# A change to a kernel

A Trainium2 kernel in raw Bass. Each change is traced through the code before it is run; then its result is given, and at the end why.

## The inputs

From the reference program:

~~~python
D_MODEL = 1024
BATCH = 1
SEQ = 2048
DEPTH = 1
DEC_BATCH = 8
DEC_SEQ = 16
PAST_LEN = 2048
CHUNK = 64
HEAD_DIM = 64
A_HEADS = 6
A_KV_HEADS = 2
A_GROUP = A_HEADS // A_KV_HEADS
WINDOW = 128
W_CHUNKS = WINDOW // CHUNK
B_HEADS = 6
B_CONV = 4
C_HEADS = 4
SB_BLOCK = 128
A_Q = A_HEADS * HEAD_DIM
A_KV = A_KV_HEADS * HEAD_DIM
B_W = B_HEADS * HEAD_DIM
C_W = C_HEADS * HEAD_DIM
MIX_W = A_Q + B_W + C_W
B_CONV_CH = 3 * B_W
IN_SIZES = (A_Q, A_KV, A_KV, B_CONV_CH, B_W, B_HEADS, B_HEADS, C_W, C_W, C_W)
IN_W = sum(IN_SIZES)
IN_SPLITS = tuple(sum(IN_SIZES[:i + 1]) for i in range(len(IN_SIZES) - 1))
D_FF = 2816
FFN_CONV = 3
N_MOD = 6
ALPHA = (2 * DEPTH) ** 0.25
BETA_INIT = (8 * DEPTH) ** -0.25
LN_EPS = 1e-5
RMS_EPS = 1e-6
NEG = -1e30
F32 = jnp.float32
kernel_name = "hybrid_streaming_encoder_step"
~~~

The reference program's inputs, by name, type and shape:

~~~text
x_prompt: float32 [1, 2048, 1024]
x_sample: float32 [8, 16, 1024]
c_prompt: float32 [1, 1024]
c_sample: float32 [8, 1024]
cache_a_k: float32 [1, 8, 128, 2, 64]
cache_a_v: float32 [1, 8, 128, 2, 64]
state_b_conv: float32 [1, 8, 3, 1152]
state_b_ssm: float32 [1, 8, 6, 64, 64]
cache_c_k: float32 [1, 8, 2048, 4, 64]
cache_c_v: float32 [1, 8, 2048, 4, 64]
state_ffn_conv: float32 [1, 8, 2, 2816]
ln_in_g: float32 [1024]
ln_in_b: float32 [1024]
w_ada: float32 [1, 1024, 6144]
b_ada: float32 [1, 6144]
w_in: float32 [1, 1024, 2956]
a_sinks: float32 [1, 6]
b_conv_w: float32 [1, 4, 1152]
b_a_log: float32 [1, 6]
b_dt_bias: float32 [1, 6]
b_norm_w: float32 [1, 64]
w_out: float32 [1, 1024, 1024]
ln1_g: float32 [1, 1024]
ln1_b: float32 [1, 1024]
w_gate: float32 [1, 1024, 2816]
w_up: float32 [1, 1024, 2816]
ffn_conv_w: float32 [1, 3, 2816]
w_down: float32 [1, 2816, 1024]
ln2_g: float32 [1, 1024]
ln2_b: float32 [1, 1024]
~~~

## The kernel

This version passes the check below. Parts that the changes do not touch are left out, as marked.

~~~python
from contextlib import ExitStack
import numpy as np
import concourse.bass as bass
from concourse import mybir
F32 = mybir.dt.float32
F32R = mybir.dt.float32r
BF16 = mybir.dt.bfloat16
ALU = mybir.AluOpType
ACT = mybir.ActivationFunctionType
AX = mybir.AxisListType
P = 128
D = 1024
DC = D // P
SEQ = 2048
DEC_B, DEC_T = 8, 16
TOKENS = SEQ + DEC_B * DEC_T
# ... lines 17 to 21 left out
C_HEADS = 4
# ... lines 23 to 25 left out
D_FF = 2816
FC = D_FF // P
# ... lines 28 to 35 left out
GROUP = 512
# ... lines 37 to 42 left out
CONV_CHUNKS = CONV_CH // P
QKT_AQ, QKT_AK, QKT_CQ, QKT_CK, QKT_N = 0, 3, 4, 6, 8
def signals(nc, ctx, stage, names):
    handles = {n: nc.alloc_semaphore(f"{stage}_{n}") for n in names.split()}
    ctx.callback(nc.clear_and_free_semaphores, list(handles.values()))
    return handles
# ... lines 49 to 82 left out
def stage_front(nc, K, IN, OUT, S):
    FT, RAW, SPLIT, ADA = 3, 4, 3, 5
    FG = FT * P
    FGROUPS = (TOKENS // P + FT - 1) // FT
    LAST = FGROUPS - 1
    HIST = B_CONV - 1
    HR = DEC_B * HIST
    NL = HIST + HR
    TAIL = DEC_B * (HIST + DEC_T)
    QKS = (QKT_CK, QKT_CK + 1, QKT_AK, QKT_CQ, QKT_CQ + 1, 0, 1, 2)
    FEATS = CONV_CHUNKS + len(QKS)
    UNITS = FEATS + DC
# ... lines 95 to 109 left out
    with ExitStack() as ctx:
        ctx.callback(nc.all_engine_barrier)
        sb = lambda name, shape: ctx.enter_context(nc.sbuf_tensor(name, shape, F32))
# ... lines 113 to 122 left out
        conv = sb("conv_sum", [P, 3, FG])
# ... lines 124 to 132 left out
        last_raw = sb("conv_last_raw", [P, CONV_CHUNKS, NL])
# ... lines 134 to 153 left out
        w_loaded = [signal(nc, ctx, "front", f"w_loaded{r}") for r in range(RAW)]
# ... lines 155 to 162 left out
        def _(sp):
# ... lines 164 to 176 left out
            def load_unit(u):
# ... lines 178 to 180 left out
                if i >= FEATS:
                    k = i - FEATS
                    at = 0
# ... lines 184 to 199 left out
            def store_feature(g, i):
                at = slice(g * FG, g * FG + tiles_of(g) * P)
# ... lines 202 to 214 left out
            def store_rows(g):
                tiles = tiles_of(g)
                at = slice(g * FG, g * FG + tiles * P)
# ... lines 218 to 267 left out
        def _(pool):
# ... lines 269 to 298 left out
        def _(pe):
# ... lines 300 to 366 left out
            for g in range(FGROUPS):
# ... lines 368 to 370 left out
                for i in range(UNITS):
# ... lines 372 to 374 left out
                    if i < FEATS:
# ... lines 376 to 380 left out
                        for k in range(DC):
                            cols = slice(k * P, (k + 1) * P)
# ... lines 383 to 388 left out
                    else:
# ... lines 390 to 397 left out
                        for t in range(tiles):
                            for j, (c0, c1) in enumerate(((0, FIRST_W), (FIRST_W, TOK_W))):
                                out = ps_B[:, 2 * t + j, 0:c1 - c0]
                                at = slice(t * P, (t + 1) * P)
# ... lines 402 to 441 left out
        def _(act):
# ... lines 443 to 477 left out
            for g in range(FGROUPS):
                tokens = tiles_of(g) * P
                own = tokens if g < LAST else tokens - P
                for i in range(UNITS):
# ... lines 482 to 485 left out
                    if i < FEATS:
                        src = ps_F[:, (g * FEATS + i) % 2, 0:tokens]
# ... lines 488 to 519 left out
        def _(dve):
# ... lines 521 to 575 left out
            def add_gate(n, half):
# ... lines 577 to 579 left out
                at = slice(half * 512, half * 512 + 512)
# ... lines 581 to 639 left out
            for kind in (1, 4):
                at = slice(kind * DC, (kind + 1) * DC)
# ... lines 642 to 701 left out
def early_mix(nc, ctx, carried):
    tensors = {"w_chunk": [P, DC, D], "mixT": [P, 2, DC, P]}
    early = {n: carried.enter_context(nc.sbuf_tensor(f"early_{n}", shape, F32)) for n, shape in tensors.items()}
# ... lines 705 to 707 left out
def stage_mix_out(nc, K, early, IN, S):
    TILES = TOKENS // P
    w_chunk, mixT, w_loaded, mix_loaded = (early[n] for n in ("w_chunk", "mixT", "w_loaded", "mix_loaded"))
    with ExitStack() as ctx:
        ctx.callback(nc.all_engine_barrier)
        sb = lambda name, shape: ctx.enter_context(nc.sbuf_tensor(name, shape, F32))
# ... lines 714 to 729 left out
        x_loaded, x1_stored, hT_stored = (
# ... lines 731 to 741 left out
        def first(n):
# ... lines 743 to 746 left out
        def _(sp):
# ... lines 748 to 756 left out
        def _(pool):
# ... lines 758 to 771 left out
        def _(pe):
            pe.sem_inc(s["out_done"], 2)
            pe.sem_inc(s["hT_ps"], 2)
            def project(n, slot, first=False):
# ... lines 776 to 779 left out
                for half, k in visits:
                        cols = slice(half * 512, half * 512 + 512)
# ... lines 782 to 801 left out
        def _(act):
# ... lines 803 to 819 left out
            def body(n, slot, uses, sample):
# ... lines 821 to 836 left out
                at = bass.ds(n * P, P)
# ... lines 838 to 843 left out
        def _(dve):
# ... lines 845 to 847 left out
            def low_of_mix(n, slot):
                dve.wait_ge(s["mix_high_ready"], n + 1)
                dve.tensor_tensor(flat(mix_low, slot), flat(mixT, slot), flat(mix_high, slot).bitcast(F32),
                                  ALU.subtract).then_inc(s["mix_split"], 1)
            low_of_mix(0, 0)
            for k in range(DC):
                dve.wait_ge(s["w_high_ready"], k + 1)
                dve.tensor_tensor(w_low[:, k, :], w_chunk[:, k, :], w_high[:, k, :].bitcast(F32),
                                  ALU.subtract).then_inc(s["w_split"], 1)
            low_of_mix(1, 1)
            dve.wait_ge(s["lnrow_loaded"], 32)
            def body(n, slot, uses, sample):
# ... lines 860 to 863 left out
                dve.wait_ge(x_loaded[slot], uses * 16 + 16)
# ... lines 865 to 873 left out
                dve.tensor_tensor(x[:, slot], x[:, slot], ln_b[:], ALU.add).then_inc(s["x1_ready"], 1)
# ... lines 875 to 882 left out
def modulate_samples(dve, hT, ps_T, modT, kind):
    split = lambda a, k: a[:, k, 0:P].rearrange("p (b t) -> p b t", b=DEC_B)
    by_sequence = lambda j, k: modT[:, j, k, 1:].unsqueeze(2).to_broadcast([P, DEC_B, DEC_T])
    for k in range(DC):
        dve.tensor_tensor(split(hT, k), split(ps_T, k), by_sequence(kind + 1, k), ALU.mult)
    dve.drain()
# ... lines 889 to 895 stand in the diff
    NMAX = max(n for _, n in PIECES)
    PAIRS = FC // 2
    PER = 2 * PAIRS
    UNITS = len(PIECES) * PER
    PRODUCTS, HALF_K = 7, DC // 2
    M5, M2, M3, M4, M1, M6, M7 = range(PRODUCTS)
    LOW_OF = {M5: 1, M2: 1, M3: 2, M4: 2, M1: 3, M6: 4, M7: 4}
    BANK_OF = {M5: 0, M2: 1, M3: 2, M4: 3, M1: 4, M6: 2, M7: 3}
    assert 2 * sum(n for _, n in PIECES) == TOKENS
    with ExitStack() as ctx:
        ctx.callback(nc.all_engine_barrier)
# ... lines 907 to 914 stand in the diff
        x_high, x_low = (sb_r(f"up_x_{n}", [P, PRODUCTS, HALF_K, NMAX]) for n in ("high", "low"))
        post = sb("up_post", [P, 2 * (HIST + 2 * NMAX) + 8 * NMAX])
        raw = post[:, 0:2 * (HIST + 2 * NMAX)].rearrange("p (f t) -> p f t", f=2)
        conv = post[:, 2 * (HIST + 2 * NMAX):2 * HIST + 8 * NMAX].rearrange("p (f t) -> p f t", f=2)
        up = post[:, 2 * HIST + 8 * NMAX:2 * HIST + 12 * NMAX].rearrange("p (f t) -> p f t", f=2)
        rows = post[:, 0:D_FF]
        taps = sb("ffn_taps", [P, FC, FFN_CONV])
        hist = sb("ffn_hist", [P, FC, HIST])
        raw_s = sb("gate_raw_samples", [P, 2, DEC_B, HIST + DEC_T])
# ... lines 924 to 930 stand in the diff
        block = ctx.enter_context(nc.Block())
        def piece_of(u):
            return u // PER
        def pair_of(u):
            return u // 2
# ... lines 936 to 938 left out
        def is_up(u):
            return u % 2 == 1
# ... lines 941 to 944 left out
        def last_piece(g):
            return g // PAIRS == len(PIECES) - 1
        def x_part(p, k, t):
            n = PIECES[p][1]
            return x_raw[:, k * HALF_K:(k + 1) * HALF_K, t * n:(t + 1) * n]
        def x_operand(p, i):
            n = PIECES[p][1]
            if i in (M3, M4):
                return x_sum[:, i - M3, :, 0:n]
# ... lines 954 to 963 stand in the diff
            n = PIECES[piece_of(u)][1]
# ... lines 965 to 980 stand in the diff
                t0, n = PIECES[p]
                for k in (1, 0):
                    ks = slice(k * HALF_K, (k + 1) * HALF_K)
                    sp.dma_start(x_raw[:, ks, 0:2 * n], S["h2T"][ks, :, t0:t0 + 2 * n].rearrange("k p t -> p k t")
# ... lines 985 to 991 stand in the diff
            load_x(0)
            load_w(1)
            for u in range(UNITS):
                if u + 2 < UNITS:
                    load_w(u + 2)
                if u and not is_up(u):
                    store_hidden(pair_of(u) - 1)
                if u % PER == 2 and piece_of(u) + 1 < len(PIECES):
                    load_x(piece_of(u) + 1)
            store_hidden(pair_of(UNITS - 1))
            sp.wait_ge(s["hidden_stored"], 16 * len(PIECES) * PAIRS)
        @block.gpsimd
        def _(pool):
            pool.dma_start(rows[0:FFN_CONV, :], IN["ffn_conv_w"][0]).then_inc(s["rows_loaded"], 16)
# ... lines 1006 to 1031 stand in the diff
                k, t = (0, 1) if i == M6 else (1, 0)
                pool.tensor_tensor(x_part(p, k, t), x_part(p, k, 0), x_part(p, k, 1), ALU.add).then_inc(s["x_sums_ready"], 1)
            def x_diagonal(p):
                pool.wait_ge(s["x_low_ready"], PRODUCTS * p + M2 + 1)
                pool.drain()
                pool.tensor_tensor(x_part(p, 0, 0), x_part(p, 0, 0), x_part(p, 1, 1), ALU.add).then_inc(s["x_sums_ready"], 1)
            def history(g):
# ... lines 1039 to 1041 left out
                pool.tensor_copy(raw[:, :, 0:HIST], hist[:, channels(g)]).then_inc(s["hist_ready"], 1)
            def sample_rows(g, u):
                pool.wait_ge(s["added"], 6 * (u - 1) + 5)
                if g:
                    pool.wait_ge(s["conv_done"], 2 * g)
                own, n = own_of(g // PAIRS), PIECES[g // PAIRS][1]
                pool.drain()
                pool.tensor_copy(raw_s[:, :, :, 0:HIST], hist_s[:, channels(g)].rearrange("p f (b t) -> p f b t", b=DEC_B))
                for f in range(2):
                    last = pool.tensor_copy(raw_s[:, f, :, HIST:], raw[:, f, HIST + own:HIST + 2 * n].rearrange(
                        "p (b t) -> p b t", b=DEC_B))
                last.then_inc(s["samples_ready"], 1)
            def save(g, u):
                pool.wait_ge(s["added"], 6 * (u - 1) + 5)
                own = own_of(g // PAIRS)
                if not last_piece(g):
                    pool.tensor_copy(hist[:, channels(g)], raw[:, :, own:own + HIST]).then_inc(s["saved"], 1)
                    return
                pool.drain()
# ... lines 1061 to 1098 stand in the diff
                    if u % PER in (11, 13):
# ... lines 1100 to 1106 stand in the diff
            for c in range(FC):
                pe.transpose(ps[:, 0, c * FFN_CONV:(c + 1) * FFN_CONV], rows[0:FFN_CONV, c * P:(c + 1) * P],
                             K["ident"][0:FFN_CONV, 0:FFN_CONV])
                last = pe.transpose(ps[:, 1, c * HR:(c + 1) * HR], rows[32:32 + HR, c * P:(c + 1) * P],
                                    K["ident"][32:32 + HR, 32:32 + HR])
            last.then_inc(s["taps_ps"], 1)
            pe.wait_ge(s["taps_ready"], 1)
            for u in range(UNITS):
                p = piece_of(u)
                n = PIECES[p][1]
                for i in range(PRODUCTS):
                    pe.wait_ge(s["low_ready"], 4 * u + LOW_OF[i])
                    if u % PER == 0:
                        pe.wait_ge(s["x_low_ready"], PRODUCTS * p + i + 1)
                    if u and i == M5:
                        pe.wait_ge(s["copied"], 2 * (u - 1) + 1)
                    if u and i == M2:
                        pe.wait_ge(s["copied"], 2 * (u - 1) + 2)
                    if u and i == M3:
                        pe.wait_ge(s["added"], 6 * (u - 1) + 4)
                    if u and i == M4:
                        pe.wait_ge(s["added"], 6 * (u - 1) + 6)
                    if i == M6:
                        pe.wait_ge(s["added"], 6 * u + 1)
                    if i == M7:
                        pe.wait_ge(s["added"], 6 * u + 2)
                    out = ps[:, BANK_OF[i], 0:n]
                    for k in range(HALF_K):
                        cols = slice(k * P, (k + 1) * P)
                        pe.matmul(out, w_high[:, i, cols], x_high[:, i, k, 0:n], start=(k == 0 and i not in (M6, M7)),
                                  stop=False, skip_group_check=True)
                        pe.matmul(out, w_high[:, i, cols], x_low[:, i, k, 0:n], start=False, stop=False,
                                  skip_group_check=True)
                        last = pe.matmul(out, w_low[:, i, cols], x_high[:, i, k, 0:n], start=False,
                                         stop=(k == HALF_K - 1), skip_group_check=True)
                    last.then_inc(s["product_done"], 1)
# ... lines 1143 to 1152 stand in the diff
            def x_rounded(p, i):
                n = PIECES[p][1]
                if i in (M5, M2):
                    act.wait_ge(s["x_loaded"], 32 * (p + 1))
                else:
                    act.wait_ge(s["x_sums_ready"], 5 * p + {M3: 1, M4: 2, M6: 3, M7: 4, M1: 5}[i])
                if p:
                    act.wait_ge(s["product_done"], PRODUCTS * (PER * p - 1) + i + 1)
                act.activation(x_high[:, i, :, 0:n], x_operand(p, i), ACT.Identity).then_inc(s["x_high_ready"], 1)
            def first_tap(g, f):
                u, own = 2 * g, own_of(g // PAIRS)
# ... lines 1164 to 1170 stand in the diff
            def silu(g):
                n = PIECES[g // PAIRS][1]
                for i, f in enumerate((1, 0)):
                    act.wait_ge(s["conv_done"], 2 * g + i + 1)
                    act.activation(conv[:, f, 0:2 * n], conv[:, f, 0:2 * n], ACT.Silu).then_inc(s["silu_done"], 1)
            def keep(u, i):
                n = PIECES[piece_of(u)][1]
                act.wait_ge(s["product_done"], PRODUCTS * u + i + 1)
                if u:
                    act.wait_ge(s["added"], 6 * (u - 1) + (3 if i == M5 else 4))
                act.activation((m5 if i == M5 else m2)[:, 0:n], ps[:, BANK_OF[i], 0:n], ACT.Identity
                               ).then_inc(s["copied"], 1)
# ... lines 1183 to 1192 left out
            act.wait_ge(s["taps_ready"], 1)
            for u in range(UNITS):
                g, p, ahead, ends = pair_of(u), piece_of(u), u + 1 < UNITS, ends_piece(u)
# ... lines 1196 to 1223 left out
        def _(dve):
            dve.wait_ge(s["taps_ps"], 1)
            dve.tensor_copy(taps[:].rearrange("p c t -> p (c t)"), ps[:, 0, 0:FC * FFN_CONV])
            dve.tensor_copy(hist_s.rearrange("p c t -> p (c t)"), ps[:, 1, 0:FC * HR]).then_inc(s["taps_ready"], 1)
            def low(u, batch):
# ... lines 1229 to 1234 stand in the diff
                dve.tensor_tensor(x_low[:, i, :, 0:n], x_operand(p, i), x_high[:, i, :, 0:n].bitcast(F32), ALU.subtract
                                  ).then_inc(s["x_low_ready"], 1)
            def product(u, i):
                dve.wait_ge(s["product_done"], PRODUCTS * u + i + 1)
                return ps[:, BANK_OF[i], 0:PIECES[piece_of(u)][1]]
            def add(out, a, b, op=ALU.add):
                dve.tensor_tensor(out, a, b, op).then_inc(s["added"], 1)
            def width(u, part):
                return part[:, 0:PIECES[piece_of(u)][1]]
            def first_late(u):
                dve.wait_ge(s["copied"], 2 * u + 1)
                g = pair_of(u)
                if is_up(u):
                    if g:
# ... lines 1249 to 1266 stand in the diff
                p = g // PAIRS
                own, n = own_of(p), PIECES[p][1]
                if last_piece(g):
                    dve.wait_ge(s["samples_ready"], g - (len(PIECES) - 1) * PAIRS + 1)
                for i, f in enumerate((1, 0)):
# ... lines 1272 to 1276 left out
                    for j in range(1, FFN_CONV):
# ... lines 1278 to 1281 left out
                        last = dve.scalar_tensor_tensor(conv[:, f, 0:own], raw[:, f, j:j + own], taps[:, c, j:j + 1],
                                                        conv[:, f, 0:own], ALU.mult, ALU.add)
                    last.then_inc(s["conv_done"], 1)
            low(0, 1)
            x_rest(0, M5)
            x_rest(0, M2)
# ... lines 1288 to 1293 stand in the diff
            x_rest(0, M7)
            for u in range(UNITS):
                g, p, ahead, ends = pair_of(u), piece_of(u), u + 1 < UNITS, ends_piece(u)
# ... lines 1297 to 1302 stand in the diff
                if ends:
# ... lines 1304 to 1309 stand in the diff
                    x_rest(p + 1, M3)
                diagonal_part(u)
                if ends:
                    x_rest(p + 1, M4)
                if ahead:
                    low(u + 1, 2)
                second_late(u)
                if ends:
                    x_rest(p + 1, M1)
                if ahead:
                    low(u + 1, 3)
                if ends:
# ... lines 1322 to 1333 stand in the diff
    with ExitStack() as ctx:
        ctx.callback(nc.all_engine_barrier)
        sb = lambda name, shape: ctx.enter_context(nc.sbuf_tensor(name, shape, F32))
        sb_r = lambda name, shape: ctx.enter_context(nc.sbuf_tensor(name, shape, F32R))
        wd, hid = sb("w_down_ring", [P, RING, 512]), sb("hidden_ring", [P, RING, FG])
# ... lines 1339 to 1351 left out
        x_loaded = [signal(nc, ctx, "down", f"x_loaded{b}") for b in range(2)]
        block = ctx.enter_context(nc.Block())
        @block.sync
        def _(sp):
            for n in range(FGROUPS * STEPS):
                it, j = n // STEPS, n % STEPS
                half, c, r = j // FC, j % FC, n % RING
                if n >= RING:
                    sp.wait_ge(s["wd_split"], n - RING + 1)
                    sp.wait_ge(s["hidden_split"], n - RING + 1)
# ... lines 1362 to 1365 left out
        def _(pool):
            def load_x(it):
                if it >= 2:
                    pool.wait_ge(s["y_stored"], 16 * (it - 1))
                pool.dma_start(x[:, it % 2, 0:TILES_OF[it]], S["x1"][BEFORE[it] * P:BEFORE[it + 1] * P, :].rearrange(
                    "(t p) d -> p t d", p=P)).then_inc(x_loaded[it % 2], 16)
# ... lines 1372 to 1404 left out
        def _(pe):
# ... lines 1406 to 1431 left out
        def _(act):
# ... lines 1433 to 1450 left out
        def _(dve):
            def split_step(n):
# ... lines 1453 to 1458 left out
                dve.tensor_tensor(act_low[:, n % SPLIT, 0:tokens], hid[:, r, 0:tokens],
                                  act_high[:, n % SPLIT, 0:tokens].bitcast(F32), ALU.subtract).then_inc(s["hidden_split"], 1)
            def copy_down(it, half, t):
                tiles, final = TILES_OF[it], it == FGROUPS - 1
                cols = slice(half * 512, half * 512 + 512)
                if t < tiles - 1:
                    dve.wait_ge(s["down_done"], 2 * (BEFORE[it] - it) + half * (tiles - 1) + t + 1)
                else:
                    dve.wait_ge(s["step_done"], it * STEPS + (half + 1) * FC)
                if half == 0 and t == 0:
                    dve.wait_ge(x_loaded[it % 2], 16 * (it // 2 + 1))
# ... lines 1470 to 1515 left out
                copy_down(final, 1, t)
                token_stats(final, t)
            for t in range(tiles):
# ... lines 1519 to 1525 stand in the diff
    SC = HD ** -0.5
    CACHE_AT, ROWS_AT = 3, 5
    with ExitStack() as ctx:
        ctx.callback(nc.all_engine_barrier)
        sb = lambda name, shape: ctx.enter_context(nc.sbuf_tensor(name, shape, F32))
# ... lines 1531 to 1562 left out
        def _(sp):
            for i in range(PIECES):
                at, tiles = slice(i * PIECE, (i + 1) * PIECE), slice(i * PER, (i + 1) * PER)
                sp.dma_start(kT[:, at], S["qkT"][QKT_AK, :, at]).then_inc(loaded[i], 16)
                sp.dma_start(qT[:, :, at], S["qkT"][QKT_AQ:QKT_AK, :, at].rearrange("g p t -> p g t")).then_inc(loaded[i], 16)
                if i == 0:
                    sp.dma_start(v_late[C:P, 0, :], S["av"][0:C, :]).then_inc(loaded[i], 16)
                sp.dma_start(v_rows[:, tiles], S["av"][at, :].rearrange("(n p) d -> p n d", p=P)).then_inc(loaded[i], 16)
# ... lines 1571 to 1581 left out
            sp.dma_start(rows(OUT["p_a_v"])[0], S["av"][SEQ - WINDOW:SEQ, :]).then_inc(s["moved"], 16)
# ... lines 1583 to 1587 left out
            def store(i):
                at = slice(i * PIECE, (i + 1) * PIECE)
                sp.wait_ge(s["mix_copied"], (i + 1) * PER)
                sp.dma_start(S["mixT"][0:G, :, at].rearrange("g p t -> p g t"), mix[:, :, at]).then_inc(s["mix_stored"], 16)
            store(0)
            sp.wait_ge(s["rows_ready"], 1)
            sp.dma_start(rows(OUT["p_a_k"])[0], ak_rows[:, 0]).then_inc(s["moved"], 16)
            for b in range(DEC_B):
                sp.dma_start(rows(OUT["s_a_k"])[b, keep:, :], ak_rows[b * DEC_T:(b + 1) * DEC_T, 1]).then_inc(s["moved"], 16)
# ... lines 1597 to 1601 left out
            sp.wait_ge(s["mix_stored"], 16 * (PIECES + 1))
        @block.gpsimd
        def _(pool):
# ... lines 1605 to 1610 left out
            pool.wait_ge(s["blank_ready"], 1)
            for h in range(A_HEADS):
                v, g = h // G, h % G
# ... lines 1614 to 1619 stand in the diff
                if t % PER == 0:
                    pe.wait_ge(loaded[t // PER], 80 if t == 0 else 64)
                if t == 0:
# ... lines 1623 to 1625 left out
                for g in range(G):
                    for c in range(2):
                        q0, k0 = t * P + c * C, (t - 1) * P + c * C
                        first = max(0, -k0)
# ... lines 1630 to 1679 left out
            def turn_rows():
                pe.wait_ge(s["s_loaded"], 48)
                pe.wait_ge(loaded[PIECES - 1], 64)
# ... lines 1683 to 1735 left out
        def _(act):
# ... lines 1737 to 1784 left out
        def _(dve):
# ... lines 1786 to 1868 left out
def early_stick(nc, ctx, carried):
    shapes = {"cqT": [P, 2, GROUP], "ckT": [P, 2, GROUP], "cv_rows": [P, GT, C_HEADS * HD], "cv_step": [P, GT, C_HEADS * HD]}
    first = {n: carried.enter_context(nc.sbuf_tensor(f"{n}_first", shape, F32)) for n, shape in shapes.items()}
    first["loaded"] = signal(nc, ctx, "early", "qkv_loaded_first")
    return first
def stage_stick(nc, K, first_group, early, IN, S):
    H, PAIRS, PIECE = C_HEADS, 2, 512
    TILES = SEQ // P
    BLOCKS = PIECE // P
    UNITS, ROWS, RING = DEC_B // 2, 32, 2
# ... lines 1879 to 1894 left out
    M = len(parts)
# ... lines 1896 to 1898 left out
    for m in range(M):
        u, j, width = parts[m]
        if j is None:
            continue
        ahead = [("keys", cached[order[m] + 1], q) for q in range(4)] if order[m] + 1 < len(cached) else []
# ... lines 1904 to 1916 left out
    with ExitStack() as ctx:
        ctx.callback(nc.all_engine_barrier)
        sb = lambda name, shape: ctx.enter_context(nc.sbuf_tensor(name, shape, F32))
# ... lines 1920 to 1958 left out
        def unit(n):
            t, p, c0, width, first, last = pieces[n]
# ... lines 1961 to 1968 left out
        def _(sp):
            new = slice(SEQ, TOKENS)
            def load_group(g):
                at = slice(g * GROUP, (g + 1) * GROUP)
# ... lines 1973 to 2030 left out
        def _(pool):
# ... lines 2032 to 2079 left out
        def _(pe):
            pe.wait_ge(s["future_ready"], 1)
            def z(n):
                t, p, c0, width, first, last = pieces[n]
# ... lines 2084 to 2106 left out
            def weigh(n):
                t, p, c0, width, first, last = pieces[n]
# ... lines 2109 to 2203 left out
        def _(act):
# ... lines 2205 to 2216 left out
            def out(n):
                t, p, c0, width, first, last = pieces[n]
# ... lines 2219 to 2225 left out
            def store(n):
                t, p, c0, width, first, last = pieces[n]
# ... lines 2228 to 2239 left out
            def copy_weights(m):
                width = parts[m][2]
                keys, cols = min(P, width), (width + P - 1) // P * P
# ... lines 2243 to 2248 left out
            def copy_rows(u):
                for h in range(2):
                    r = slice(h * HD, (h + 1) * HD)
                    src = ps_S[r, 0:P].rearrange("d (b p h t) -> d p b h t", b=2, p=PAIRS, h=2)[:, :, :, h]
# ... lines 2253 to 2287 left out
        def _(dve):
            dve.wait_ge(s["ones_ready"], 1)
            def leave(n):
                width, first = pieces[n][3], pieces[n][4]
# ... lines 2292 to 2335 left out
def delta_masks(nc, ctx):
    return {n: ctx.enter_context(nc.sbuf_tensor(f"delta_{n}", s, F32)) for n, s in DELTA_MASKS.items()}
def build_delta_masks(pool, M):
# ... lines 2339 to 2369 left out
    for sample, size in ((0, C), (1, DEC_T)):
        m = in_seq[:, sample, 0:P // size].unsqueeze(2)
        same_block(pool, m, 0, size, 0.0)
        for t in (run_sum, seq_sum):
            same_block(pool, t[:, sample].rearrange("p (b t) -> p b t", t=size), 0, size, 0.0)
# ... lines 2375 to 2381 stand in the diff
    LEVELS, SLOTS, LATE = DELTA_LEVELS, 4, 3
    GATE = {0: slice(0, H), 1: slice(H, 2 * H)}
    QG, KBE, BETA, KD = range(4)
    CHUNKS = 2 * (TILES - 1)
    with ExitStack() as ctx:
        ctx.callback(nc.all_engine_barrier)
        sb = lambda name, shape: ctx.enter_context(nc.sbuf_tensor(name, shape, F32))
# ... lines 2389 to 2452 left out
        def at(h):
# ... lines 2454 to 2457 left out
        def _(sp):
# ... lines 2459 to 2474 left out
            def load_first_group():
                at, done = slice(0, GROUP), first_group["loaded"]
# ... lines 2477 to 2500 left out
            for hh in range(2):
                r = rows_of[hh]
                src = IN["state_b_ssm"][0].rearrange("b (j a) k v -> a k (b j) v", a=2)[hh]
# ... lines 2504 to 2518 left out
        def _(pool):
# ... lines 2520 to 2593 left out
            for k in range(TILES + 1):
# ... lines 2595 to 2604 left out
                if k == 0:
                    sample_operands()
                if exists(k + 1):
# ... lines 2608 to 2613 stand in the diff
                for i in range(H):
                    for c in range(2):
                        r = rows_of[c]
                        last = pe.matmul(bank[r, i * C:(i + 1) * C], lhs(r, i), rhs(r, i), start=first and i == 0, stop=True,
                                         skip_group_check=True)
                return last
            def norms(n, heads):
                if 0 in heads:
                    pe.wait_ge(s["squares_ready"], n + 1)
                else:
                    pe.wait_ge(s["sums_ready"], n + 1)
# ... lines 2625 to 2661 left out
            def products(n, half):
                pe.wait_ge(s["wgt_ready"], 2 * n + half + 1)
                r = rows_of[half]
                for j in range(J):
                    for c in range(2):
                        cols = rows_of[c]
# ... lines 2668 to 2871 left out
        def _(act):
# ... lines 2873 to 2887 left out
            def weights(n, half):
# ... lines 2889 to 3007 left out
        def _(dve):
# ... lines 3009 to 3043 left out
                dve.tensor_copy(sums[:, 0:2 * H + seqs * J], small[:, GC:GC + 2 * H + seqs * J]).then_inc(s["sums_ready"], 1)
# ... lines 3045 to 3101 left out
            def squares_summed(n):
                dve.wait_ge(s["sq_ready"], n + 1)
                dve.tensor_reduce(out_ss[:], by_head(out_sq[:]), AX.X, ALU.add).then_inc(s["out_ss_ready"], 1)
# ... lines 3105 to 3168 left out
                if exists(k - 1):
                    output(k - 1)
def scratch(nc, kind="Internal"):
# ... lines 3172 to 3178 stand in the diff
              "modT": [P, 4, DC, N_COND], "gates": [P, 2, 2, D]}
    return {n: ctx.enter_context(nc.sbuf_tensor(f"const_{n}", s, F32)) for n, s in shapes.items()}
# ... lines 3181 to 3186 stand in the diff
            stage_front(nc, K, IN, OUT, S)
        with ExitStack() as carried:
# ... lines 3189 to 3203 stand in the diff
    for who, b, t in (("p", 1, SEQ), ("s", DEC_B, DEC_T)):
        shapes |= {f"{who}_a_k": (1, b, WINDOW, A_KV, HD), f"{who}_a_v": (1, b, WINDOW, A_KV, HD),
                   f"{who}_b_conv": (1, b, B_CONV - 1, CONV_CH), f"{who}_b_ssm": (1, b, B_HEADS, HD, HD),
                   f"{who}_c_k": (1, b, t, C_HEADS, HD), f"{who}_c_v": (1, b, t, C_HEADS, HD),
                   f"{who}_ffn_conv": (1, b, FFN_CONV - 1, D_FF)}
# ... lines 3209 to 3225 left out
~~~

## The check

Each version is built for the chip and then run in the instruction-level simulator with its race detector on. The run must end, and the outputs must be finite and agree with the reference within bounds. A version can fail by a data race, a semaphore race, a deadlock, NaN or inf, wrong values, a read of memory that it has not written, or a refusal by the build. The simulator fills memory that was never written with NaN and refuses most reads of bytes that still belong to an earlier tile.

## Change 1, to the kernel above

~~~diff
--- before.py
+++ after.py
@@ -889,7 +889,7 @@
     for k in range(DC):
         last = dve.tensor_tensor(split(hT, k), split(hT, k), by_sequence(kind, k), ALU.add)
     return last
-def stage_ffn_up(nc, K, IN, S, last_raw):
+def stage_ffn_up(nc, K, IN, S, w_sums, last_raw):
     HIST = FFN_CONV - 1
     HR = DEC_B * HIST
     PIECES = ((0, 368), (736, 360), (1456, 360))
@@ -907,8 +907,8 @@
         sb = lambda name, shape: ctx.enter_context(nc.sbuf_tensor(name, shape, F32))
         sb_r = lambda name, shape: ctx.enter_context(nc.sbuf_tensor(name, shape, F32R))
         ps = ctx.enter_context(nc.psum_tensor("ps_products", [P, 5, 512], F32))
-        w_raw = sb("up_w_raw", [P, 2, 4, 512])
-        w_sum = sb("up_w_sum", [P, 5, 512])
+        w_raw = sb("up_w_raw", [P, 2, 6, 512])
+        w_diff = sb("up_w_diff", [P, 512])
         w_high, w_low = (sb_r(f"up_w_{n}", [P, PRODUCTS, 512]) for n in ("high", "low"))
         x_raw = sb("up_x_raw", [P, DC, 2 * NMAX])
         x_sum = sb("up_x_sum", [P, 2, HALF_K, NMAX])
@@ -924,7 +924,7 @@
         spare = K["gates"][:, 0].rearrange("p a d -> p (a d)")
         m5, m2, part_1, part_2 = (spare[:, i * NMAX:(i + 1) * NMAX] for i in range(4))
         hist_s = spare[:, 4 * NMAX:4 * NMAX + FC * HR].rearrange("p (c t) -> p c t", c=FC)
-        s = signals(nc, ctx, "up", "rows_loaded taps_ps taps_ready x_loaded x_sums_ready x_high_ready x_low_ready sums_ready "
+        s = signals(nc, ctx, "up", "rows_loaded taps_ps taps_ready x_loaded x_sums_ready x_high_ready x_low_ready diff_ready "
                              "high_ready low_ready product_done copied added hist_ready samples_ready tap_done conv_done "
                              "silu_done hidden_ready saved hidden_stored")
         w_loaded = [signal(nc, ctx, "up", f"w_loaded{b}") for b in range(2)]
@@ -954,10 +954,9 @@
             return {M5: x_part(p, 1, 1), M2: x_part(p, 0, 0), M1: x_part(p, 0, 0), M6: x_part(p, 0, 1),
                     M7: x_part(p, 1, 0)}[i]
         def w_operand(u, batch):
-            quarters = w_raw[:, u % 2]
-            return {1: w_sum[:, 0:2], 2: quarters[:, 0:4:3], 3: w_sum[:, 2:3], 4: w_sum[:, 3:5]}[batch]
+            return w_diff[:] if batch == 3 else w_raw[:, u % 2, {1: slice(0, 2), 2: slice(2, 4), 4: slice(4, 6)}[batch]]
         def w_slots(split, batch):
-            return {1: split[:, M5:M2 + 1], 2: split[:, M3:M4 + 1], 3: split[:, M1:M1 + 1], 4: split[:, M6:M7 + 1]}[batch]
+            return {1: split[:, M5:M2 + 1], 2: split[:, M3:M4 + 1], 3: split[:, M1], 4: split[:, M6:M7 + 1]}[batch]
         def used_by(batch):
             return {1: M2, 2: M4, 3: M1, 4: M7}[batch]
         def result(u, f, t):
@@ -965,16 +964,21 @@
             return up[:, f, t * n:(t + 1) * n] if is_up(u) else raw[:, f, HIST + t * n:HIST + (t + 1) * n]
         @block.sync
         def _(sp):
-            weights = [IN[n][0].rearrange("(k p) f -> p k f", p=P) for n in ("w_gate", "w_up")]
+            by_row = lambda w: w.rearrange("(k p) f -> p k f", p=P)
+            weights = [by_row(IN[n][0]) for n in ("w_gate", "w_up")]
+            row_sums = [by_row(S["w_row_sums"][w]) for w in range(2)]
+            col_sums = [by_row(S["w_col_sums"][w]) for w in range(2)]
+            sp.wait_ge(w_sums["added"], 64)
             def load_w(u):
                 if u >= 2:
-                    sp.wait_ge(s["sums_ready"], 3 * (u - 2) + 3)
-                    sp.wait_ge(s["low_ready"], 4 * (u - 2) + 2)
-                c = pair_of(u) % PAIRS
-                for f in range(2):
-                    at = (c + f * PAIRS) * P
-                    sp.dma_start(w_raw[:, u % 2, 2 * f:2 * f + 2].rearrange("p h (k c) -> p (h k) c", c=P),
-                                 weights[u % 2][:, :, at:at + P]).then_inc(w_loaded[u % 2], 16)
+                    sp.wait_ge(s["low_ready"], 4 * (u - 2) + 4)
+                w, cols = u % 2, [slice((pair_of(u) % PAIRS + f * PAIRS) * P, (pair_of(u) % PAIRS + f * PAIRS + 1) * P)
+                                  for f in range(2)]
+                quarter = lambda q, n=1: w_raw[:, u % 2, q:q + n].rearrange("p h (k c) -> p (h k) c", c=P)
+                for q, src in ((0, row_sums[w][:, :, cols[0]]), (1, row_sums[w][:, :, cols[1]]),
+                               (2, weights[w][:, 0:HALF_K, cols[0]]), (3, weights[w][:, HALF_K:DC, cols[1]])):
+                    sp.dma_start(quarter(q), src).then_inc(w_loaded[u % 2], 16)
+                sp.dma_start(quarter(4, 2), col_sums[w][:, :, cols[0]]).then_inc(w_loaded[u % 2], 16)
             def load_x(p):
                 if p:
                     sp.wait_ge(s["x_low_ready"], PRODUCTS * p)
@@ -985,7 +989,7 @@
                                  ).then_inc(s["x_loaded"], 16)
             def store_hidden(g):
                 t0, n = PIECES[g // PAIRS]
-                sp.wait_ge(s["hidden_ready"], 2 * g + 2)
+                sp.wait_ge(s["hidden_ready"], g + 1)
                 sp.dma_start(S["hidden"][channels(g), :, t0:t0 + 2 * n].rearrange("f p t -> p f t"), up[:, :, 0:2 * n]
                              ).then_inc(s["hidden_stored"], 16)
             load_w(0)
@@ -1006,26 +1010,10 @@
             pool.dma_start(rows[32:32 + HR, :], IN["state_ffn_conv"].rearrange("l b t c -> (l b t) c")
                            ).then_inc(s["rows_loaded"], 16)
             pool.memset(hist[:], 0.0)
-            def sum_ends(u):
-                q = w_raw[:, u % 2]
-                pool.wait_ge(w_loaded[u % 2], 32 * (u // 2 + 1))
-                if u:
-                    pool.wait_ge(s["low_ready"], 4 * (u - 1) + 1)
-                pool.tensor_tensor(w_sum[:, 0:2], q[:, 0:4:2], q[:, 1:4:2], ALU.add).then_inc(s["sums_ready"], 1)
-            def sum_diagonal(u):
-                q = w_raw[:, u % 2]
-                if u:
-                    pool.wait_ge(s["low_ready"], 4 * (u - 1) + 3)
-                pool.tensor_tensor(w_sum[:, 2], q[:, 0], q[:, 3], ALU.add).then_inc(s["sums_ready"], 1)
-            def sum_differences(u):
-                q = w_raw[:, u % 2]
-                if u:
-                    pool.wait_ge(s["low_ready"], 4 * (u - 1) + 4)
-                pool.tensor_tensor(w_sum[:, 3:5], q[:, 2:0:-1], q[:, 0:4:3], ALU.subtract).then_inc(s["sums_ready"], 1)
             def x_difference(p, i):
                 pool.wait_ge(s["x_loaded"], 32 * (p + 1))
                 n = PIECES[p][1]
-                a, b = (x_part(p, 0, 1), x_part(p, 1, 1)) if i == M3 else (x_part(p, 1, 0), x_part(p, 0, 0))
+                a, b = (x_part(p, 1, 1), x_part(p, 0, 1)) if i == M3 else (x_part(p, 0, 0), x_part(p, 1, 0))
                 pool.tensor_tensor(x_sum[:, i - M3, :, 0:n], a, b, ALU.subtract).then_inc(s["x_sums_ready"], 1)
             def x_add(p, i):
                 pool.drain()
@@ -1061,38 +1049,20 @@
                 pool.tensor_copy(last_raw[:, channels(g), 0:HIST], raw[:, :, own:own + HIST])
                 pool.tensor_copy(last_raw[:, channels(g), HIST:].rearrange("p f (b t) -> p f b t", b=DEC_B),
                                  raw_s[:, :, :, DEC_T:]).then_inc(s["saved"], 1)
-            def gate_hidden(g):
-                n = PIECES[g // PAIRS][1]
-                u = 2 * g + 1
-                for i, f in enumerate((1, 0)):
-                    pool.wait_ge(s["added"], 6 * u + (5 if f else 6))
-                    pool.wait_ge(s["silu_done"], 2 * g + i + 1)
-                    pool.tensor_tensor(up[:, f, 0:2 * n], up[:, f, 0:2 * n], conv[:, f, 0:2 * n], ALU.mult
-                                       ).then_inc(s["hidden_ready"], 1)
-            sum_ends(0)
             x_difference(0, M3)
             x_difference(0, M4)
-            sum_diagonal(0)
             x_add(0, M6)
             x_add(0, M7)
             x_diagonal(0)
-            sum_differences(0)
             pool.wait_ge(s["taps_ready"], 1)
             for u in range(UNITS):
-                g, p, ahead = pair_of(u), piece_of(u), u + 1 < UNITS
-                if is_up(u) and last_piece(g):
-                    sample_rows(g, u)
-                if ahead:
-                    sum_ends(u + 1)
-                if not is_up(u):
-                    if g:
-                        gate_hidden(g - 1)
+                g, p = pair_of(u), piece_of(u)
+                if is_up(u):
+                    if last_piece(g):
+                        sample_rows(g, u)
+                    save(g, u)
+                else:
                     history(g)
-                if ahead:
-                    sum_diagonal(u + 1)
-                    sum_differences(u + 1)
-                if is_up(u):
-                    save(g, u)
                 if p + 1 < len(PIECES):
                     if u % PER in (7, 9):
                         x_difference(p + 1, M3 if u % PER == 7 else M4)
@@ -1100,7 +1070,6 @@
                         x_add(p + 1, M6 if u % PER == 11 else M7)
                 if ends_piece(u):
                     x_diagonal(p + 1)
-            gate_hidden(pair_of(UNITS - 1))
         @block.tensor
         def _(pe):
             pe.wait_ge(s["rows_loaded"], 32)
@@ -1143,10 +1112,10 @@
         @block.scalar
         def _(act):
             def high(u, batch):
-                if batch == 2:
-                    act.wait_ge(w_loaded[u % 2], 32 * (u // 2 + 1))
+                if batch == 3:
+                    act.wait_ge(s["diff_ready"], u + 1)
                 else:
-                    act.wait_ge(s["sums_ready"], 3 * u + {1: 1, 3: 2, 4: 3}[batch])
+                    act.wait_ge(w_loaded[u % 2], 80 * (u // 2 + 1))
                 if u:
                     act.wait_ge(s["product_done"], PRODUCTS * (u - 1) + used_by(batch) + 1)
                 act.activation(w_slots(w_high, batch), w_operand(u, batch), ACT.Identity).then_inc(s["high_ready"], 1)
@@ -1164,7 +1133,7 @@
                 act.wait_ge(s["added"], 6 * u + (5 if f else 6))
                 act.wait_ge(s["hist_ready"], g + 1)
                 if g:
-                    act.wait_ge(s["hidden_ready"], 2 * g)
+                    act.wait_ge(s["hidden_ready"], g)
                 c = g % PAIRS + f * PAIRS
                 act.activation(conv[:, f, 0:own], raw[:, f, 0:own], ACT.Identity, scale=taps[:, c, 0:1]
                                ).then_inc(s["tap_done"], 1)
@@ -1229,6 +1198,11 @@
                 dve.wait_ge(s["high_ready"], 4 * u + batch)
                 dve.tensor_tensor(w_slots(w_low, batch), w_operand(u, batch), w_slots(w_high, batch).bitcast(F32),
                                   ALU.subtract).then_inc(s["low_ready"], 1)
+            def difference(u):
+                dve.wait_ge(w_loaded[u % 2], 80 * (u // 2 + 1))
+                if u:
+                    dve.wait_ge(s["low_ready"], 4 * (u - 1) + 3)
+                dve.tensor_tensor(w_diff[:], w_raw[:, u % 2, 2], w_raw[:, u % 2, 3], ALU.subtract).then_inc(s["diff_ready"], 1)
             def x_rest(p, i):
                 n = PIECES[p][1]
                 dve.wait_ge(s["x_high_ready"], PRODUCTS * p + i + 1)
@@ -1249,18 +1223,24 @@
                         dve.wait_ge(s["hidden_stored"], 16 * g)
                 elif g:
                     dve.wait_ge(s["saved"], g)
-                add(result(u, 0, 1), product(u, M3), width(u, m5))
+                add(result(u, 0, 1), width(u, m5), product(u, M3), ALU.subtract)
             def second_early(u):
                 dve.wait_ge(s["copied"], 2 * u + 2)
-                add(result(u, 1, 0), product(u, M4), width(u, m2))
+                add(result(u, 1, 0), width(u, m2), product(u, M4), ALU.subtract)
             def diagonal_part(u):
                 add(width(u, part_1), product(u, M1), width(u, m5), ALU.subtract)
             def second_late(u):
                 add(width(u, part_2), product(u, M6), width(u, m2), ALU.subtract)
                 dve.drain()
-                add(result(u, 1, 1), product(u, M1), width(u, part_2))
+                add(result(u, 1, 1), width(u, part_2), product(u, M1), ALU.subtract)
             def first_early(u):
                 add(result(u, 0, 0), product(u, M7), width(u, part_1))
+            def gate_hidden(g):
+                n = PIECES[g // PAIRS][1]
+                dve.wait_ge(s["silu_done"], 2 * g + 2)
+                dve.drain()
+                dve.tensor_tensor(up[:, :, 0:2 * n], up[:, :, 0:2 * n], conv[:, :, 0:2 * n], ALU.mult
+                                  ).then_inc(s["hidden_ready"], 1)
             def by_seq(t):
                 return t.rearrange("p (b t) -> p b t", b=DEC_B)
             def convolve(g):
@@ -1288,6 +1268,7 @@
             low(0, 2)
             x_rest(0, M3)
             x_rest(0, M4)
+            difference(0)
             low(0, 3)
             x_rest(0, M1)
             x_rest(0, M6)
@@ -1297,6 +1278,8 @@
                 if u:
                     first_early(u - 1)
                 low(u, 4)
+                if g and not is_up(u):
+                    gate_hidden(g - 1)
                 if is_up(u):
                     convolve(g)
                 first_late(u)
@@ -1304,6 +1287,7 @@
                     x_rest(p + 1, M5)
                 if ahead:
                     low(u + 1, 1)
+                    difference(u + 1)
                 second_early(u)
                 if ends:
                     x_rest(p + 1, M2)
@@ -1322,12 +1306,13 @@
                     x_rest(p + 1, M6)
                     x_rest(p + 1, M7)
             first_early(UNITS - 1)
+            gate_hidden(pair_of(UNITS - 1))
 def stage_ffn_down(nc, K, IN, OUT, S, last_raw):
     HIST = FFN_CONV - 1
     NL = HIST + DEC_B * HIST
     TILES_OF = (4, 4, 4, 3, 2)
     FGROUPS, FT = len(TILES_OF), max(TILES_OF)
-    RING, SPLIT = 6, 2
+    RING, SPLIT = 8, 4
     FG, STEPS = FT * P, 2 * FC
     BEFORE = [sum(TILES_OF[:it]) for it in range(FGROUPS + 1)]
     assert BEFORE[-1] * P == TOKENS
@@ -1519,7 +1504,21 @@
                 centred(final, t)
                 dve.drain()
                 scaled(final, t).then_inc(s["y_ready"], 1)
-def stage_window(nc, K, M, IN, OUT, S):
+def weight_sums(nc, ctx):
+    return signals(nc, ctx, "weight_sums", "copied0 copied1 copied2 copied3 added")
+def weight_sum(n, IN, S):
+    w = IN[("w_gate", "w_up")[n // 2]][0]
+    if n % 2 == 0:
+        return S["w_row_sums"][n // 2], w[0:D // 2, :], w[D // 2:D, :]
+    return S["w_col_sums"][n // 2], w[:, 0:D_FF // 2], w[:, D_FF // 2:D_FF]
+def copy_first_part(pool, n, w_sums, IN, S):
+    total, first, _ = weight_sum(n, IN, S)
+    pool.dma_start(total, first).then_inc(w_sums[f"copied{n}"], 16)
+def add_second_part(pool, n, w_sums, IN, S):
+    total, _, second = weight_sum(n, IN, S)
+    pool.wait_ge(w_sums[f"copied{n}"], 16)
+    pool.dma_start(total, second, accum_op=ALU.add, max_dma_last_dim=4 * D_FF // 2).then_inc(w_sums["added"], 16)
+def stage_window(nc, K, M, w_sums, IN, OUT, S):
     TILES, PIECE = SEQ // P, 512
     PIECES, PER = SEQ // PIECE, PIECE // P
     G, C, KEYS, SKEYS = A_GROUP, HD, 3 * HD, WINDOW + DEC_T
@@ -1614,6 +1613,8 @@
                 r = slice(v * C + g * DEC_T, v * C + (g + 1) * DEC_T)
                 pool.dma_start(s_sink[r], IN["a_sinks"][0:1, h:h + 1].to_broadcast([DEC_T, 1])).then_inc(s["sink_loaded"], 16)
             build_delta_masks(pool, M)
+            for n in range(4):
+                copy_first_part(pool, n, w_sums, IN, S)
         @block.tensor
         def _(pe):
             def scores(t):
@@ -2375,7 +2376,7 @@
         pool.affine_select(out=run_sum[:, sample], in_=run_sum[:, sample], compare_op=ALU.is_ge,
                            fill=0.0, base=0, pattern=[[1, P]], channel_multiplier=-1)
     pool.drain()
-def stage_delta(nc, K, M, first_group, IN, OUT, S):
+def stage_delta(nc, K, M, first_group, w_sums, IN, OUT, S):
     TILES = SEQ // P + 1
     H, J, C = B_HEADS, B_HEADS // 2, HD
     W = H * HD
@@ -2608,6 +2609,8 @@
                     first_masks(k + 1)
                 if exists(k - 1):
                     squared_and_gated(k - 1)
+                if k in (2, 5, 8, 11):
+                    add_second_part(pool, (k - 2) // 3, w_sums, IN, S)
         @block.tensor
         def _(pe):
             def quadrants(bank, lhs, rhs, first):
@@ -3172,7 +3175,7 @@
     shapes = {"x0": [TOKENS, D], "convT": [CONV_CHUNKS, P, TOKENS], "qkT": [QKT_N, P, TOKENS],
               "av": [TOKENS, P], "zba": [TOKENS, ZBA_W], "cv": [TOKENS, C_HEADS * HD],
               "mixT": [DC, P, TOKENS], "x1": [TOKENS, D], "h2T": [DC, P, TOKENS],
-              "hidden": [FC, P, TOKENS]}
+              "hidden": [FC, P, TOKENS], "w_row_sums": [2, D // 2, D_FF], "w_col_sums": [2, D, D_FF // 2]}
     return {n: nc.dram_tensor(f"scratch_{n}", s, F32, kind=kind).ap() for n, s in shapes.items()}
 def constants(nc, ctx):
     shapes = {"ident": [P, P], "ones": [P, P],
@@ -3181,6 +3184,7 @@
 def program(nc, IN, OUT, S):
     with ExitStack() as ctx:
         K = constants(nc, ctx)
+        w_sums = weight_sums(nc, ctx)
         with ExitStack() as selection:
             K["sel"] = selection.enter_context(nc.sbuf_tensor("const_sel", [N_COND, 2, P], F32))
             build_constants(nc, K)
@@ -3189,15 +3193,15 @@
             first_group = early_stick(nc, ctx, carried)
             with ExitStack() as masks:
                 M = delta_masks(nc, masks)
-                stage_window(nc, K, M, IN, OUT, S)
-                stage_delta(nc, K, M, first_group, IN, OUT, S)
+                stage_window(nc, K, M, w_sums, IN, OUT, S)
+                stage_delta(nc, K, M, first_group, w_sums, IN, OUT, S)
             with ExitStack() as weights:
                 early = early_mix(nc, ctx, weights)
                 stage_stick(nc, K, first_group, early, IN, S)
                 stage_mix_out(nc, K, early, IN, S)
         with ExitStack() as kept:
             last_raw = kept.enter_context(nc.sbuf_tensor("ffn_last_raw", [P, FC, (FFN_CONV - 1) * (1 + DEC_B)], F32))
-            stage_ffn_up(nc, K, IN, S, last_raw)
+            stage_ffn_up(nc, K, IN, S, w_sums, last_raw)
             stage_ffn_down(nc, K, IN, OUT, S, last_raw)
 def output_shapes():
     shapes = {"y_prompt": (1, SEQ, D), "y_sample": (DEC_B, DEC_T, D)}
~~~

### Trace

1. The diff in order.
   - `stage_ffn_up` gains `w_sums`.
   - `w_raw` becomes [P,2,6,512]. `w_sum` [P,5,512] is replaced by `w_diff` [P,512], and `sums_ready` by `diff_ready`.
   - `w_operand` and `w_slots` are re-indexed.
   - `load_w` issues five DMAs from two DRAM sum tensors and the weights. `hidden_ready` is counted once per g.
   - Pool loses the three weight sums and `gate_hidden`; `x_difference` swaps its operands.
   - ACT `high` and `first_tap` change their waits.
   - DVE gains `difference` and `gate_hidden`, and four result adds change sign or order.
   - Down stage: RING 6→8, SPLIT 2→4.
   - New DRAM copies are issued in `stage_window`, and accumulating DMAs in `stage_delta`. Scratch tensors, a signal set and arguments are added.

2. Algebra. Write W(k,f) and X(k,t). The slots give M5=(W00+W10)X11, M2=(W01+W11)X00, M3=W00(X11-X01), M4=W11(X00-X10), M1=(W00-W11)(X00+X11), M6=(W00+W01)(X00+X01), M7=(W10+W11)(X10+X11).
   - (f0,t1) = m5-M3 = W10X11+W00X01, correct.
   - (f1,t0) = m2-M4 = W01X00+W11X10, correct.
   - (f0,t0): bank 3 holds M4+M7, plus M1-m5. The sum is W11X00-W11X10+W10X10+W10X11+W11X10+W11X11+W00X00+W00X11-W11X00-W11X11-W00X11-W10X11 = W00X00+W10X10, correct.
   - (f1,t1): bank 2 holds M3+M6, minus m2, minus M1. The sum is W00X11-W00X01+W00X00+W00X01+W01X00+W01X01-W01X00-W11X00-W00X00-W00X11+W11X00+W11X11 = W01X01+W11X11, correct.
   Each changed add has one PSUM input, within the limit the Trainium skill's PSUM page gives for VectorE.

3. Do the loaded slots match? `row_sums[w]` is [P,4,2816], and a 128-column slice fills `quarter(q)`, [P,4,128]. `cols[1]` ends at 22*128 = 2816 at most. `weights[:, 0:HALF_K, cols[0]]` is W00 in slot 2; `weights[:, HALF_K:DC, cols[1]]` is W11 in slot 3. `col_sums` is [P,8,1408]; `cols[0]` ends at 1408 at most, and `quarter(4, 2)` is [P,8,128] with k 0..3 in slot 4 (M6) and 4..7 in slot 5 (M7). `difference` gives slot 2 minus slot 3, W00-W11. Batch 3 is [P,512] on both sides. Shapes and meanings agree.

4. Load counts. Five DMAs of 16 give 80, so u=0 and 1 wait for 80, u=2 for 160, and the last, u=65, for 80*33. Can load u+2 fill the count for u early? `load_w(u+2)` waits for `low_ready` 4u+4, reached only after every batch of u was read, hence after 80 had arrived. Readers of buffer u%2 are ACT `high`, DVE `low` and `difference`. The last batch waits for `high_ready` 4u+4, and `difference(u)` is covered through `diff_ready`, `high(u,3)` and `low(u,3)`. The overwrite is ordered.

5. `w_diff` reuse. `difference(u+1)` waits for `low_ready` 4u+3, that is `low(u,3)`, which itself waited for `high_ready` 4u+3. Both readers are finished. The VectorE page denies that the per-op DRAIN makes same-engine read-after-write safe, so the new read in `low(u+1,3)` needs a wait or an explicit drain. Its wait on `high_ready` follows ACT's wait on `diff_ready`, so the chain supplies one.

6. `gate_hidden` on DVE. At u=2 it runs for g=0: `up` was completed by `first_early(1)`, and an explicit `dve.drain()` stands between. `silu_done` 2 covers both halves of `conv`. `hidden_ready` becomes 1; `store_hidden(0)` waits for 1, and `first_tap(1)` waits for 1 before rewriting `conv`. `up` is rewritten at u=3 after `hidden_stored` 16. The last, g=32, follows `first_early(65)`, giving 33, and the store waits for 33.

7. Can the gate deadlock? At even u it stands before `first_late(u)`, and so holds back PE's M6 and M7 of u. ACT's `silu(g-1)` sits in left-out lines. In the passing kernel Pool ran `gate_hidden(g-1)` before `sum_diagonal(u+1)`, which ACT needed for `high(u+1,3)`, so `silu(g-1)` must precede that call on ACT. Work ACT may have in front of it (`keep(u)`, `high(u+1,1)`, `high(u+1,2)`) needs only M5 to M4 of u, adds of u-1 and `load_w(u+1)`, which waits for `low(u-1,4)`. M4 waits for `added` 6(u-1)+6, produced by `first_early(u-1)`, in front of the gate. No cycle forms there. On SP, `load_w(u+2)` at even u needs `low(u,4)`, also in front of the gate, so the store that u+1 needs is reached.

8. Startup. `high(0,3)` needs `difference(0)`, placed after `x_rest(0, M4)`. ACT's startup order is left out; the DVE order batch 2, M3, M4, batch 3 would match a mirrored ACT order, and nothing printed contradicts it. Pool reaches `x_diagonal(0)` needing `x_low_ready` 2, supplied by M5 and M2, whose inputs are loaded directly.

9. Waits lost with Pool's removed blocks. The pacing through `low_ready` goes, but `save` still waits for `added` 6(u-1)+5. `gate_hidden` also used to give Pool `silu_done`, and so `conv_done` 2g, before `history(g)` writes `raw[:, :, 0:HIST]`. Is `history` bare now? Its three first lines are left out; `sample_rows` carries its own `conv_done` wait of the same value. The printed lines cannot settle it, so some doubt stays. For `x_difference(p+1, M3)` at u%PER 7, `save` at that u implies products of piece p are running, and these follow the splits of its x operands.

10. The DRAM sums. Each `copy_first_part` has its own semaphore `copied{n}`, and `add_second_part` waits for 16 on it. The DMA page of the Trainium skill asks for that completion wait before an accumulate on the same bytes, and allows accumulation only from GpSimd. k in (2,5,8,11) gives n=0..3, all inside `range(TILES + 1)` with TILES=17. The four adds have four separate destinations and total 64; SP waits for exactly 64 before any `load_w`. The signal set lives in the outer stack, so no stage clears it. Sources and destinations are [512,2816] and [1024,1408] on both sides. `max_dma_last_dim` is 5632, which equals 1408 fp32 in bytes; how the builder takes it is not printed.

11. Space. In the up stage old 8+5 rows of 2 KiB equal new 12+1. In the down stage the two rings grow by 8 KiB together; the split buffers grow by 2 slots each, and their full list is left out, so the total cannot be formed. Printed indexing uses `n % RING`, `n % SPLIT` and `n - RING + 1`, which scale over 220 steps.

12. Weighing. No certain fault appears. Residual doubts are the left-out waits in `history`, down-stage space, and the accumulate's size argument. The riskiest new access is SP's read of the DRAM sums, closed by `sp.wait_ge(w_sums["added"], 64)` behind `pool.wait_ge(w_sums[f"copied{n}"], 16)`. The forecast is a pass.

Verdict before the run: it passes the check (chance of passing: 80 in 100).

### Result

The version failed with a data race.

~~~text
RaceCondition: Single-core race (core 0)
WRITE(ffn_hist) without proper synchronization with prior op READ(ffn_hist) which is Pool instruction #608, but this WRITE is only synchronized with Pool instructions through #607.
Prior Instruction I-23056 :  PL TensorCopy out=[dt.float32@up_post_set:[[4420, 128], [738, 2], [1, 2]]] in=[dt.float32@ffn_hist_set:[[44, 128], [22, 2], [1, 2]]]  update:S[up_hist_ready]++1
Current Instruction I-23058 :  PL TensorCopy wait:S[up_added]>=5 out=[dt.float32@ffn_hist_set:[[44, 128], [22, 2], [1, 2]]] in=[dt.float32@up_post_set+736:[[4420, 128], [738, 2], [1, 2]]]  update:S[up_saved]++1
~~~

## Trying a fix

The current WRITE is the copy in `save(0, 1)` into `hist`; the prior READ, Pool #608, is the copy in `history(0)`. Its wait, `added` 6*(1-1)+5 = 5, follows DVE adds that do not need `hist_ready`, so Pool is covered only through #607. Before, Pool ran `sum_diagonal(2)` ahead of `save(0, 1)`, waiting for `low_ready` 7. That followed `high(1, 3)` and `sums_ready` 5, the signal of `sum_diagonal(1)`, issued after `history(0)`. Removing the Pool weight sums cut this chain. The write needs completion of the earlier Pool read. `save` already drains, but only past the early return; moving that `pool.drain()` above the branch serves both branches without a new semaphore. `sample_rows` and `x_add` already drain.

~~~diff
--- before.py
+++ after.py
@@ -1043,8 +1043,8 @@
                 pool.wait_ge(s["added"], 6 * (u - 1) + 5)
                 own = own_of(g // PAIRS)
+                pool.drain()
                 if not last_piece(g):
                     pool.tensor_copy(hist[:, channels(g)], raw[:, :, own:own + HIST]).then_inc(s["saved"], 1)
                     return
-                pool.drain()
                 pool.tensor_copy(last_raw[:, channels(g), 0:HIST], raw[:, :, own:own + HIST])
                 pool.tensor_copy(last_raw[:, channels(g), HIST:].rearrange("p f (b t) -> p f b t", b=DEC_B),
~~~

The drain completes `history(g)` before `save` overwrites the same channels, in every piece but the last, where `save` writes `last_raw`. It also orders the saves of one piece before the histories of the next. It waits only for Pool work already issued, so it adds no cycle, count or space. What remains is a fault hidden behind this one: the left-out waits of `history`, the deeper down-stage rings, or the DRAM sums. A pass is likely. Chance of passing: 82 in 100.

The patched version passed the check.

The patched version passed, so the reported race is gone and no second one showed; it was not run on a chip. The patch cures the fault: `pool.drain()` puts every earlier Pool operation before the copy into `hist`, a little more than this pair needs, and gives up any overlap of that copy with them. The last piece keeps its drain. A drain after the copy in `history` would order the pair too. No part of the change is undone.

## Why change 1 failed

The rule is the checker's: two Pool instructions that touch the same bytes, at least one of them writing, count as ordered only through a wait or a drain that covers the first one's completion, not through program order. Before the change the weight sums that followed `history` supplied this, though they never touched `hist`.

On a chip this pair looks harmless: both copies use the same 128 partitions from one start, and the Trainium skill's GPSIMD page says that a core starts the next instruction only after finishing its share.

The trace in hindsight. Step 9 went wrong. It set out to list the waits lost with Pool's removed blocks, wrote that "The pacing through `low_ready` goes, but `save` still waits for `added` 6(u-1)+5", and took that wait as enough without asking which Pool instruction it covers. It then turned to `conv_done` and the unprinted waits in front of `history`. Those could not help, because the missing order lies after the read.

The printed wait for `hist_ready` stands in `first_tap(g, f)`, behind a wait for `added` 12g+5 or 12g+6. The count that `save(g, 2g+1)` awaits is 12g+5, supplied by `second_late(2g)`, so nothing behind that `hist_ready` wait can supply it. Some lines are left out, but the message confirms for g=0 that no other path covers the read.

Step 12's "No certain fault appears" falls with it. Step 1 also miscounts: the diff changes three result adds, in `first_late`, `second_early` and the second add of `second_late`, not four; nothing later rests on that number. The counts in steps 4, 6, 7 and 11 hold on a recount, and the pass of the patched version showed no second fault.

To carry over. When a change removes instructions from Pool, take each pair of remaining Pool instructions that touch the same bytes and of which at least one writes, write-after-read included, and find the semaphore or drain that carries the first one's completion to the second; a removed wait may have ordered buffers that its own instruction never touched.
